# A change to a kernel

A Trainium2 kernel in raw Bass for eight cores. Each change is traced through the code before it is run; then its result is given, and at the end why.

## The inputs

From the reference program:

~~~python
D_MODEL = 1024
BATCH = 8
SEQ = 4096
DEPTH = 1
PLE_DIM = 256
D_FF = 2816
D_MIX = D_MODEL
CHUNK = 128
GM_HEADS = 4
GM_HEAD_DIM = 128
GM_WIDTH = GM_HEADS * GM_HEAD_DIM
SB_HEADS = 8
SB_HEAD_DIM = 64
SB_WIDTH = SB_HEADS * SB_HEAD_DIM
SB_BLOCK = 128
MIX_IN_WIDTH = 2 * GM_WIDTH + 3 * SB_WIDTH
EPS = 1e-6
kernel_name = "hybrid_gmlp_stickbreaking_macaron_block"
def setup_inputs(seed: int = 0) -> dict:
    key = jax.random.key(seed)
    ks = jax.random.split(key, 18)
    f32 = jnp.float32
    def nrm(k, shape, fan_in):
        return jax.random.normal(k, shape, f32) * (fan_in ** -0.5)
    def gain(k, shape):
        return jnp.ones(shape, f32) + 0.05 * jax.random.normal(k, shape, f32)
    return {
        "x": jax.random.normal(ks[0], (BATCH, SEQ, D_MODEL), f32),
        "p": jax.random.normal(ks[1], (DEPTH, BATCH, SEQ, PLE_DIM), f32),
        "ffn1_norm": gain(ks[2], (DEPTH, D_MODEL)),
        "ffn1_w_in": nrm(ks[3], (DEPTH, D_MODEL, 2 * D_FF), D_MODEL),
        "ffn1_w_out": nrm(ks[4], (DEPTH, D_FF, D_MODEL), D_FF),
        "mix_norm": gain(ks[5], (DEPTH, D_MODEL)),
        "w_mix_in": nrm(ks[6], (DEPTH, D_MODEL, MIX_IN_WIDTH), D_MODEL),
        "gmlp_v_norm": gain(ks[7], (DEPTH, GM_WIDTH)),
        "gmlp_w_s": nrm(ks[8], (DEPTH, GM_HEADS, CHUNK, CHUNK), CHUNK),
        "gmlp_b": jnp.ones((DEPTH, GM_HEADS, CHUNK), f32) + 0.1 * jax.random.normal(ks[9], (DEPTH, GM_HEADS, CHUNK), f32),
        "w_mix_out": nrm(ks[10], (DEPTH, D_MIX, D_MODEL), D_MIX),
        "ffn2_norm": gain(ks[11], (DEPTH, D_MODEL)),
        "ffn2_w_in": nrm(ks[12], (DEPTH, D_MODEL, 2 * D_FF), D_MODEL),
        "ffn2_w_out": nrm(ks[13], (DEPTH, D_FF, D_MODEL), D_FF),
        "ple_norm": gain(ks[14], (DEPTH, D_MODEL)),
        "ple_w_gate": nrm(ks[15], (DEPTH, D_MODEL, D_MODEL), D_MODEL),
        "ple_w_proj": nrm(ks[16], (DEPTH, PLE_DIM, D_MODEL), PLE_DIM),
        "final_norm": gain(ks[17], (D_MODEL,)),
    }
~~~

## The kernel

This version passes the check below. Parts that the changes do not touch are left out, as marked.

~~~python
import numpy as np
import concourse.bass as bass
import concourse.mybir as mybir
from concourse.bass_utils import run_bass_kernel_spmd
F32 = mybir.dt.float32
BF16 = mybir.dt.bfloat16
AF = mybir.ActivationFunctionType
ALU = mybir.AluOpType
D = 1024
DFF = 2816
NFF = DFF // 128
T = 512
EPS = 1e-6
RING = 12
NP = 4
NA = 3
NKV = 3
EARLY = 0.94
ENGS = ("pe", "act", "dve", "pool", "sp")
class Res:
    __slots__ = ("name", "w", "r")
    def __init__(self, name):
        self.name = name
        self.w = None
        self.r = {}
class Op:
    __slots__ = ("eng", "seq", "fn", "waits", "needed", "dma", "val")
class Sched:
    def __init__(self):
        self.q = {e: [] for e in ENGS}
        self.ncomp = {e: 0 for e in ENGS}
        self.obs = {e: {} for e in ENGS}
        self.dma_cnt = {}
    def op(self, eng, fn, reads=(), writes=(), dma=None, extra=()):
        o = Op()
        o.eng = eng
        o.fn = fn
        o.dma = dma
        o.needed = False
        o.val = 0
        waits = {}
        obs = self.obs[eng]
        def need(p):
            if p.dma is None:
                key = p.eng
                if p.eng == eng and eng == "pe" and dma is None:
                    return
            else:
                key = "dma:" + p.dma
            if obs.get(key, 0) >= p.seq:
                return
            cur = waits.get(key)
            if cur is None or cur.seq < p.seq:
                waits[key] = p
        for r in reads:
            if r.w is not None:
                need(r.w)
        for w in writes:
            if w.w is not None:
                need(w.w)
            for p in w.r.values():
                need(p)
        for p in extra:
            need(p)
        for key, p in waits.items():
            obs[key] = p.seq
            p.needed = True
        o.waits = list(waits.values())
        if dma is None:
            self.ncomp[eng] += 1
            o.seq = self.ncomp[eng]
            key = eng
        else:
            self.dma_cnt[dma] = self.dma_cnt.get(dma, 0) + 1
            o.seq = self.dma_cnt[dma]
            key = "dma:" + dma
        for r in reads:
            cur = r.r.get(key)
            if cur is None or cur.seq < o.seq:
                r.r[key] = o
        for w in writes:
            w.w = o
            w.r = {}
        self.q[eng].append(o)
        return o
    def emit(self, nc, block):
        sems = {e: nc.alloc_semaphore("s_" + e) for e in ENGS}
        dsems = {c: nc.alloc_semaphore("d_" + c) for c in self.dma_cnt}
# ... lines 89 to 94 left out
        def runner(ename):
            def f(eng):
                for o in self.q[ename]:
                    for p in o.waits:
                        if p.dma is None:
                            eng.wait_ge(sems[p.eng], p.val)
                        else:
                            eng.wait_ge(dsems[p.dma], 16 * p.seq)
                    ins = o.fn(eng)
                    if o.dma is not None:
# ... lines 105 to 113 left out
class Buf:
    __slots__ = ("ap", "res", "chan")
    def __init__(self, ap, res, chan=None):
        self.ap = ap
        self.res = res if isinstance(res, list) else [res]
        self.chan = chan
def f_mm(out, lhsT, rhs, start, stop, skip=False):
    if skip:
        return lambda e: e.matmul(out, lhsT, rhs, start=start, stop=stop, skip_group_check=True)
    return lambda e: e.matmul(out, lhsT, rhs, start=start, stop=stop)
def f_act(out, in_, func, bias=None, scale=None, accum_out=None):
    kw = {}
    if bias is not None:
        kw["bias"] = bias
    if scale is not None:
        kw["scale"] = scale
    if accum_out is not None:
        kw["accum_out"] = accum_out
    return lambda e: e.activation(out, in_, func, **kw)
def f_copy(out, in_):
    return lambda e: e.tensor_copy(out, in_)
def f_acopy(out, in_):
    return lambda e: e.activation(out, in_, AF.Copy)
def f_tt(out, in0, in1, op):
    return lambda e: e.tensor_tensor(out, in0, in1, op)
def f_ts(out, in0, s1, s2, op0, op1=None):
    if op1 is None:
        return lambda e: e.tensor_scalar(out, in0, s1, None, op0)
    return lambda e: e.tensor_scalar(out, in0, s1, s2, op0, op1)
def f_stt(out, in0, scalar, in1, op0, op1):
    return lambda e: e.scalar_tensor_tensor(out, in0, scalar, in1, op0, op1)
def f_scan(out, in0, in1, init, op0, op1):
    return lambda e: e.tensor_tensor_scan(out, in0, in1, init, op0, op1)
def f_dmat(out, in_):
    return lambda e: e.dma_start_transpose(out=out, in_=in_)
def f_memset(ap, v):
    return lambda e: e.memset(ap, v)
def f_dma(out, in_):
    return lambda e: e.dma_start(out=out, in_=in_)
def tile_unit_order():
# ... lines 154 to 168 left out
    for kp in range(4):
# ... lines 170 to 172 left out
    for kc in range(4):
        order.append(("mi_k", kc))
    for kp in range(4):
# ... lines 176 to 188 left out
def build(NT, interleave_on=True):
    nc = bass.Bass("TRN2", target_bir_lowering=False)
    S_TOK = NT * T
    def din(name, shape):
        return nc.dram_tensor(name, shape, F32, kind="ExternalInput").ap()
    order = tile_unit_order()
    NU = len(order)
    xT_d = din("xT", [D, S_TOK])
    pT_d = din("pT", [256, S_TOK])
# ... lines 198 to 203 left out
    outT_d = nc.dram_tensor("outT", [D, S_TOK], F32, kind="ExternalOutput").ap()
    uidx = {u: i for i, u in enumerate(order)}
    wscr = nc.dram_tensor("wscr", [NU, 128, 1024], BF16).ap()
    hscr = nc.dram_tensor("hscr", [NT, D, T], F32).ap()
    kvscr = nc.dram_tensor("kvscr", [NT, 128, 4096], BF16).ap()
    off = [(nc.sbuf_base + 63) // 64 * 64]
    top = nc.sbuf_top
    def salloc(name, shape, dtype, at=None):
        esz = 4 if dtype == F32 else 2
        n = 1
        for s in shape[1:]:
            n *= s
        nbytes = n * esz
        if at is None:
            o = off[0]
            off[0] += (nbytes + 63) // 64 * 64
            assert off[0] <= top, "SBUF overflow %d > %d" % (off[0], top)
        else:
            o = at
        return nc.alloc_sbuf_tensor_at(name, shape, dtype, offset=o), o
    scanm, _ = salloc("scanm", [128, 640], BF16)
    ones_bf, _ = salloc("ones_bf", [128, 128], BF16)
    ones_bf = ones_bf[:, :]
    g32, _ = salloc("g32", [128, 40], F32)
    gvg, _ = salloc("gvg", [128, 512], F32)
    bbc, _ = salloc("bbc", [128, 4, 128], F32)
    wsT, _ = salloc("wsT", [128, 4, 128], BF16)
    ssq, _ = salloc("ssq", [128, 4], F32)
    rs1, _ = salloc("rs1", [128, 4], F32)
    junk, _ = salloc("junk", [128, 4], F32)
    biasc, _ = salloc("biasc", [128, 4], F32)
    kvcur, _ = salloc("kvcur", [128, 4, 1024], BF16)
# ... lines 236 to 238 left out
    xnT, _ = salloc("xnT", [128, 8, T], BF16)
    gmo = [salloc("gmo%d" % i, [128, 4, T], BF16)[0] for i in range(2)]
    sbo, _ = salloc("sbo", [128, 4, T], BF16)
    pT, _ = salloc("pT", [128, 2, T], BF16)
    hid, scr_off = salloc("hid", [128, NFF, T], BF16)
    efb = [salloc("ef%d" % i, [128, T], F32)[0] for i in range(2)]
    upb = [salloc("up%d" % i, [128, T], F32)[0] for i in range(2)]
    sqb = [salloc("sq%d" % i, [128, T], BF16)[0] for i in range(8)]
    rrb = [salloc("rr%d" % i, [128, T], F32)[0] for i in range(2)]
    stp = [salloc("stp%d" % i, [128, T], F32)[0] for i in range(2)]
    ring = [salloc("ring%d" % i, [128, 1024], BF16)[0] for i in range(RING)]
    Pb = [salloc("P%d" % i, [128, 2, T + 1], F32)[0] for i in range(NP)]
    Ab = [salloc("A%d" % i, [128, 2, T], BF16)[0] for i in range(NA)]
    ATb = [salloc("AT%d" % i, [128, 8, T], BF16)[0] for i in range(2)]
    cst = salloc("cst", [128, 768], F32, at=scr_off)[0]
    wsm = salloc("wsm", [128, 4, 128], F32, at=scr_off + 4096)[0]
    scr_res = [Res("scr%d" % i) for i in range(NFF)]
    guT = salloc("guT", [128, 4, T], BF16, at=scr_off)[0]
    guT_res = [scr_res[i] for i in range(4)]
    gvn = salloc("gvn", [128, 4, T], BF16, at=scr_off + 4096)[0]
    gvn_res = [scr_res[4 + i] for i in range(4)]
    print("SBUF used %d of %d" % (off[0], top))
    zp = [nc.alloc_psum_tensor("zp%d" % i, [128, 1024], F32) for i in range(2)]
    hbank = [nc.alloc_psum_tensor("bank%d" % i, [128, 512], F32) for i in range(4, 8)]
    banks = [zp[0][:, 0:512], zp[0][:, 512:1024], zp[1][:, 0:512], zp[1][:, 512:1024]] + [b[:, :] for b in hbank]
    bank_res = [Res("bank%d" % i) for i in range(8)]
    R_const = Res("const")
    R_g = Res("g32")
    hT_resb = [[Res("hT%d_%d" % (i, k)) for k in range(8)] for i in range(3)]
    xnT_res = [Res("xnT%d" % k) for k in range(8)]
    gmo_res = [[Res("gmo%d_%d" % (i, k)) for k in range(4)] for i in range(2)]
    sbo_res = [Res("sbo%d" % k) for k in range(4)]
    qTb_res = [[Res("qT%d_%d" % (i, k)) for k in range(4)] for i in range(2)]
    kvcur_res = [Res("kvcur%d" % k) for k in range(4)]
    kvb_res = [Res("kvb%d" % k) for k in range(NKV)]
    kvscr_res = [Res("kvscr%d" % t) for t in range(NT)]
    hscr_res = [[Res("hscr%d_%d" % (t, g)) for g in range(4)] for t in range(NT)]
    P_res = [Res("P%d" % i) for i in range(NP)]
    A_res = [Res("A%d" % i) for i in range(NA)]
    AT_res = [[Res("AT%d_%d" % (i, b)) for b in range(4)] for i in range(2)]
    pT_res = [Res("pT%d" % k) for k in range(2)]
    ef_res = [Res("ef%d" % i) for i in range(2)]
    up_res = [Res("up%d" % i) for i in range(2)]
    sq_res = [Res("sq%d" % i) for i in range(8)]
    rr_res = [Res("rr%d" % i) for i in range(2)]
    stp_res = [Res("stp%d" % i) for i in range(2)]
    ring_res = [Res("ring%d" % i) for i in range(RING)]
    ssq_res = Res("ssq")
    rs1_res = Res("rs1")
    junk_res = Res("junk")
    misc_res = Res("misc")
    wscr_res = [Res("wscr%d" % i) for i in range(NU)]
    class DrySched:
        def op(self, *a, **k):
            return None
    class DryRing:
        def __init__(self):
            self.stream = []
        def get(self, u):
            self.stream.append(u)
            return Buf(ring[0], ring_res[0])
    counts = {}
    def program(S, rg, dry):
        class BankPool:
            def __init__(self, ids):
                self.ids = ids
                self.i = 0
            def next(self):
                b = self.ids[self.i % len(self.ids)]
                self.i += 1
                return Buf(banks[b], bank_res[b])
        allbanks = BankPool(list(range(8)))
        pools = {}
        pools["side"] = BankPool([5, 6, 7])
        def emit_copy(eng, out, in_, reads, writes):
            if eng == "act":
                S.op("act", f_acopy(out, in_), reads=reads, writes=writes)
            else:
                S.op(eng, f_copy(out, in_), reads=reads, writes=writes)
        S.op("sp", f_dma(cst[:, :], cst_d[:, :]), writes=scr_res[0:4], dma="c0")
        S.op("sp", f_dma(g32[:, :], norms_d[:, :]), writes=[R_g], dma="c1")
        S.op("sp", f_dma(gvg[:, :], gvn_d.partition_broadcast(128)), writes=[misc_res], dma="c2")
        S.op("sp", f_dma(bbc[:, :, :].rearrange("p h t -> p (h t)"), gb_d.partition_broadcast(128)), writes=[misc_res], dma="c3")
        S.op("sp", f_dma(wsm[:, :, :], gws_d[:, :, :]), writes=scr_res[4:6], dma="c4")
        S.op("dve", f_memset(ones_bf, 1.0), writes=[R_const])
        S.op("dve", f_memset(biasc[:, 0:1], 1024.0 * EPS), writes=[R_const])
        S.op("dve", f_memset(biasc[:, 1:2], 512.0 * EPS), writes=[R_const])
        S.op("dve", f_memset(biasc[:, 2:4], 1.0), writes=[R_const])
        S.op("dve", f_copy(scanm[:, :], cst[:, 128:768]), reads=scr_res[0:4], writes=[R_const])
        S.op("dve", f_ts(g32[:, :], g32[:, :], 32.0, None, ALU.mult), reads=[R_g], writes=[R_g])
        S.op("dve", f_ts(gvg[:, :], gvg[:, :], float(np.sqrt(512.0)), None, ALU.mult), reads=[misc_res], writes=[misc_res])
        for h in range(4):
            S.op("dve", f_tt(wsT[:, h, :], wsm[:, h, :], cst[:, 0:128], ALU.mult), reads=scr_res[0:6], writes=[misc_res])
        rr_i = [0]
        def square(hb, k):
            S.op("act", f_act(sqb[k][:, :], hTb[hb][:, k, :], AF.Square), reads=[hT_resb[hb][k]], writes=[sq_res[k]])
        def warm_ln():
            S.op("act", f_act(junk[:, 0:1], biasc[:, 2:3], AF.Ln), reads=[R_const], writes=[junk_res])
# ... lines 337 to 345 left out
        def norm_apply(ni, hb, k, r, out, out_res):
            S.op("dve", f_stt(out, hTb[hb][:, k, :], g32[:, ni * 8 + k:ni * 8 + k + 1], rrb[r][:, :], ALU.mult, ALU.mult),
                 reads=[hT_resb[hb][k], rr_res[r], R_g], writes=[out_res])
        def norm(ni, hb, bp, r=None):
            if r is None:
                r = norm_scale(bp)
            for k in range(8):
                norm_apply(ni, hb, k, r, xnT[:, k, :], xnT_res[k])
        def proj_group(us, src, src_res, bp):
            ws = [rg.get(u) for u in us]
            bks = [bp.next() for _ in us]
            for k in range(8):
                for w, bk in zip(ws, bks):
                    S.op("pe", f_mm(bk.ap, w.ap[:, k * 128:(k + 1) * 128], src[:, k, :], k == 0, k == 7),
                         reads=w.res + [src_res[k]], writes=bk.res)
            return bks
        pending = []
        def step_pending():
            if pending:
                try:
                    next(pending[0])
                except StopIteration:
                    pending.pop(0)
        def proj8(w, src, src_res, bank):
            for k in range(8):
                S.op("pe", f_mm(bank.ap, w.ap[:, k * 128:(k + 1) * 128], src[:, k, :], k == 0, k == 7),
                     reads=w.res + [src_res[k]], writes=bank.res)
        def ffn_gen(fi, ni, hb, bp, r=None):
            hT = hTb[hb]
            hT_res = hT_resb[hb]
            norm(ni, hb, bp, r)
            yield
            first = proj_group([("in", fi, 0, 0), ("in", fi, 0, 1), ("in", fi, 1, 0)], xnT, xnT_res, bp)
            yield
            for c in range(NFF):
                if c == 0:
                    bg, bu = first[0], first[1]
                else:
                    if c == 1:
                        bg = first[2]
                    else:
                        wg = rg.get(("in", fi, c, 0))
                        bg = bp.next()
                        proj8(wg, xnT, xnT_res, bg)
                        yield
                    wu = rg.get(("in", fi, c, 1))
                    bu = bp.next()
                    proj8(wu, xnT, xnT_res, bu)
                i = c % 2
                ef = efb[i][:, :]
                er = [ef_res[i]]
                S.op("act", f_act(ef, bg.ap, AF.Sigmoid), reads=bg.res, writes=er)
                S.op("dve", f_tt(ef, ef, bg.ap, ALU.mult), reads=er + bg.res, writes=er)
                S.op("act", f_acopy(upb[i][:, :], bu.ap), reads=bu.res, writes=[up_res[i]])
                S.op("pool", f_tt(hid[:, c, :], ef, upb[i][:, :], ALU.mult), reads=er + [up_res[i]], writes=[scr_res[c]])
                step_pending()
                yield
            while pending:
                step_pending()
            for j in range(8):
                by = bp.next()
                for piece in range(3):
                    w = rg.get(("out", fi, j, piece))
                    c0 = piece * 8
                    c1 = min(c0 + 8, NFF)
                    for c in range(c0, c1):
                        ci = c - c0
                        S.op("pe", f_mm(by.ap, w.ap[:, ci * 128:(ci + 1) * 128], hid[:, c, :], c == 0, c == NFF - 1),
                             reads=w.res + [scr_res[c]], writes=by.res)
                    if piece < 2:
                        yield
                S.op("dve", f_stt(hT[:, j, :], by.ap, 0.5, hT[:, j, :], ALU.mult, ALU.add), reads=by.res + [hT_res[j]], writes=[hT_res[j]])
                if j == 7:
                    warm_ln()
                square(hb, j)
                if j < 7:
                    yield
        def hbuf(t):
            return 0 if t == 0 else 1 if t % 2 else 2
        def load_x(ti):
            hb = hbuf(ti)
            for g in range(4):
                S.op("sp", f_dma(hTb[hb][:, 2 * g:2 * g + 2, :],
                                 xT_d[g * 256:(g + 1) * 256, ti * T:(ti + 1) * T].rearrange("(k p) t -> p k t", p=128)),
                     writes=[hT_resb[hb][2 * g], hT_resb[hb][2 * g + 1]], dma="x%d_%d" % (hb, g))
        def h_pieces(ti, g):
            return hscr[ti, g * 256:(g + 1) * 256, :].rearrange("(k p) t -> p k t", p=128)
        def spill_h(ti):
            hb = hbuf(ti)
            for g in range(4):
                S.op("sp", f_dma(h_pieces(ti, g), hTb[hb][:, 2 * g:2 * g + 2, :]),
                     reads=[hT_resb[hb][2 * g], hT_resb[hb][2 * g + 1]], writes=[hscr_res[ti][g]], dma="hs%d_%d" % (hb, g))
        def load_h(ti, hb):
            for g in range(4):
                S.op("sp", f_dma(hTb[hb][:, 2 * g:2 * g + 2, :], h_pieces(ti, g)), reads=[hscr_res[ti][g]],
                     writes=[hT_resb[hb][2 * g], hT_resb[hb][2 * g + 1]], dma="hl%d_%d" % (hb, g))
        def front_gen(ti, bp, r=None):
            for _ in ffn_gen(0, 0, hbuf(ti), bp, r):
                yield
            norm(1, hbuf(ti), bp)
            yield
        def run(gen):
            n = 0
            for _ in gen:
                n += 1
            return n
        def mix_front_gen(ti, nxt, bp):
            qT = qTb[ti % 2]
            qT_res = qTb_res[ti % 2]
            wv = []
            def u_proj(oc):
                w = rg.get(("mi_u", oc))
                bk = bp.next()
                proj8(w, xnT, xnT_res, bk)
                return lambda: S.op("act", f_act(guT[:, oc, :], bk.ap, AF.Gelu), reads=bk.res, writes=[guT_res[oc]])
            def gv_proj(tb):
                if tb == 0:
                    wv.extend(rg.get(("mi_gv", kp)) for kp in range(4))
# ... lines 464 to 468 left out
                def evac():
                    S.op("act", f_act(gvn[:, tb, :], bk.ap, AF.Gelu), reads=bk.res, writes=[gvn_res[tb]])
                    S.op("act", f_act(efb[tb % 2][:, :], gvn[:, tb, :], AF.Square, accum_out=ssq[:, tb:tb + 1]),
                         reads=[gvn_res[tb]], writes=[ef_res[tb % 2], ssq_res])
                return evac
            for grp in ((0, 1, 2), (3, 4, 5), (6, 7)):
                evacs = [u_proj(i) if i < 4 else gv_proj(i - 4) for i in grp]
                for ev in evacs:
                    ev()
                for _ in grp:
                    yield
            for qc in range(4):
                w = rg.get(("mi_q", qc))
                bk = bp.next()
                proj8(w, xnT, xnT_res, bk)
# ... lines 484 to 487 left out
            S.op("act", f_act(rs1[:, 0:4], ssq[:, 0:4], AF.Ln, bias=biasc[:, 1:2]), reads=[ssq_res, R_const], writes=[rs1_res])
            S.op("act", f_act(rs1[:, 0:4], rs1[:, 0:4], AF.Exp, scale=-0.5), reads=[rs1_res], writes=[rs1_res])
            pre_r.append(norm_scale(bp))
            for tb in range(4):
                S.op("dve", f_stt(gvn[:, tb, :], gvn[:, tb, :], rs1[:, tb:tb + 1], gvg[:, :], ALU.mult, ALU.mult),
                     reads=[gvn_res[tb], rs1_res, misc_res], writes=[gvn_res[tb]])
            yield
            for kc in range(4):
                w = rg.get(("mi_k", kc))
                bk = bp.next()
                proj8(w, xnT, xnT_res, bk)
                emit_copy("act", kvcur[:, kc, 0:512], bk.ap, bk.res, [kvcur_res[kc]])
                yield
            wv = [rg.get(("mi_v", kp)) for kp in range(4)]
            for tb in range(4):
                bk = bp.next()
                for k in range(8):
                    w = wv[k // 2]
                    S.op("pe", f_mm(bk.ap, xnT[:, k, tb * 128:(tb + 1) * 128], w.ap[:, (k % 2) * 512:(k % 2 + 1) * 512], k == 0, k == 7),
                         reads=w.res + [xnT_res[k]], writes=bk.res)
                emit_copy("act", kvcur[:, :, 512 + tb * 128:640 + tb * 128], bk.ap.rearrange("p (h d) -> p h d", h=4), bk.res, kvcur_res)
                yield
            if ti + 1 < NT:
                S.op("sp", f_dma(kvscr[ti, :, :], kvcur[:, :, :].rearrange("p h c -> p (h c)")), reads=kvcur_res, writes=[kvscr_res[ti]], dma="ks")
            for h in range(4):
                bk = bp.next()
                for tb in range(4):
                    S.op("pe", f_mm(bk.ap[:, tb * 128:(tb + 1) * 128], gvn[:, tb, h * 128:(h + 1) * 128], wsT[:, h, :], tb == 0, tb == 3),
                         reads=[gvn_res[tb], misc_res], writes=bk.res)
                ef = efb[h % 2]
                S.op("dve", f_tt(ef[:, :].rearrange("p (b t) -> p b t", b=4), bk.ap.rearrange("p (b t) -> p b t", b=4),
                                 bbc[:, h:h + 1, :].broadcast_to([128, 4, 128]), ALU.add),
                     reads=bk.res + [misc_res], writes=[ef_res[h % 2]])
                S.op("dve", f_tt(gmo[ti % 2][:, h, :], ef[:, :], guT[:, h, :], ALU.mult),
                     reads=[ef_res[h % 2], guT_res[h]], writes=[gmo_res[ti % 2][h]])
                yield
        def attention_gen(ti):
            qT = qTb[ti % 2]
            qT_res = qTb_res[ti % 2]
            items = [(hp, c) for hp in range(4) for c in range(ti, -1, -1)]
            NI = len(items)
            N = 4 * NI
            avb = Buf(banks[4], bank_res[4])
            kvs = {}
            kvn = [0]
            old = [m for m in range(NI) if items[m][1] < ti]
            def kv_load(q):
                if q >= len(old):
                    return
                m = old[q]
# ... lines 538 to 546 left out
            nextq = [NKV]
            def width(n):
                m, b = divmod(n, 4)
                return (b + 1) * 128 if items[m][1] == ti else T
            def carry(n):
# ... lines 552 to 555 left out
                else:
                    w0 = T - width(n - 4)
                    j = (n - 4) % NP
                    S.op("act", f_acopy(Pb[i][:, :, T:T + 1], Pb[j][:, :, w0:w0 + 1]), reads=[P_res[j]], writes=[P_res[i]])
            def s1(n):
                m, b = divmod(n, 4)
                hp, c = items[m]
                w0 = T - width(n)
                kv, kvr = kvs[m]
                z = zp[n % 2]
                zr = [bank_res[2 * (n % 2)], bank_res[2 * (n % 2) + 1]]
                for h in range(2):
                    S.op("pe", f_mm(z[:, h * T + w0:(h + 1) * T], qT[h * 64:(h + 1) * 64, hp, b * 128:(b + 1) * 128],
                                    kv[h * 64:(h + 1) * 64, 0:T - w0], True, True),
                         reads=kvr + [qT_res[hp]], writes=[zr[h]])
                zz = z[:, :].rearrange("p (h c) -> p h c", h=2)[:, :, w0:T]
                S.op("act", f_act(zz, zz, AF.Sigmoid, scale=-1.0), reads=zr, writes=zr)
            def s2(n):
                m, b = divmod(n, 4)
                w0 = T - width(n)
                z = zp[n % 2]
                i = n % NP
                P = Pb[i]
                for h in range(2):
                    if w0 + 128 <= T and items[m][1] == ti:
                        mk = scanm[:, 640 - (T - w0):640]
                    else:
                        mk = scanm[:, 0:T]
                    S.op("dve", f_scan(P[:, h, w0:T][:, ::-1], z[:, h * T + w0:(h + 1) * T][:, ::-1], mk[:, ::-1],
                                       P[:, h, T:T + 1], ALU.mult, ALU.max),
                         reads=[bank_res[2 * (n % 2) + h], P_res[i], R_const], writes=[P_res[i]])
                S.op("pool", f_tt(Ab[n % NA][:, :, 0:T - w0], P[:, :, w0 + 1:T + 1], P[:, :, w0:T], ALU.subtract),
                     reads=[P_res[i]], writes=[A_res[n % NA]])
            def s3(n):
                m, b = divmod(n, 4)
                w = width(n)
                A = Ab[n % NA]
                AT = ATb[m % 2]
                if w == T:
                    S.op("sp", f_dmat(AT[:, :, b * 128:(b + 1) * 128], A[:, :, :].rearrange("p h c -> p (h c)")),
                         reads=[A_res[n % NA]], writes=[AT_res[m % 2][b]], dma="t%d0" % (n % NA))
                else:
                    for h in range(2):
                        S.op("sp", f_dmat(AT[:, 4 * h:4 * h + b + 1, b * 128:(b + 1) * 128], A[:, h, 0:w]),
                             reads=[A_res[n % NA]], writes=[AT_res[m % 2][b]], dma="t%d%d" % (n % NA, h))
            def s4(m):
                hp, c = items[m]
                kv, kvr = kvs[m]
                AT = ATb[m % 2]
                for j in range(4):
                    t0 = j * 128 if c == ti else 0
                    for h in range(2):
                        S.op("pe", f_mm(avb.ap[h * 64:(h + 1) * 64, t0:T], kv[:, 512 + j * 128 + h * 64:512 + j * 128 + (h + 1) * 64],
                                        AT[:, 4 * h + j, t0:T], c == ti and j == 0, c == 0 and j == 3, skip=True),
                             reads=kvr + AT_res[m % 2], writes=avb.res)
                if c == 0:
                    S.op("dve", f_copy(sbo[:, hp, :], avb.ap), reads=avb.res, writes=[sbo_res[hp]])
                if c < ti:
                    kv_load(nextq[0])
                    nextq[0] += 1
            for n in range(N + 9):
# ... lines 617 to 625 left out
                if 0 <= n - 3 < N:
                    s3(n - 3)
                if n >= 8 and n % 4 == 0 and (n - 8) // 4 < NI:
                    s4((n - 8) // 4)
                yield
        def mix_out(ti):
            hb = hbuf(ti)
            hT = hTb[hb]
            hT_res = hT_resb[hb]
            for j in range(8):
                w = rg.get(("mo", j))
                bk = allbanks.next()
                for k in range(8):
                    src = gmo[ti % 2][:, k, :] if k < 4 else sbo[:, k - 4, :]
                    res = gmo_res[ti % 2][k] if k < 4 else sbo_res[k - 4]
                    S.op("pe", f_mm(bk.ap, w.ap[:, k * 128:(k + 1) * 128], src, k == 0, k == 7), reads=w.res + [res], writes=bk.res)
                S.op("dve", f_tt(hT[:, j, :], bk.ap, hT[:, j, :], ALU.add), reads=bk.res + [hT_res[j]], writes=[hT_res[j]])
            if ti + 1 < NT:
                spill_h(ti)
        def load_p(ti):
            for kk in range(2):
                S.op("sp", f_dma(stp[kk][:, :], pT_d[kk * 128:(kk + 1) * 128, ti * T:(ti + 1) * T]), writes=[stp_res[kk]], dma="p%d" % kk)
        def ple_gen(hb, bp, after):
            hT = hTb[hb]
            hT_res = hT_resb[hb]
            norm(3, hb, bp)
            yield
            first = proj_group([("pg", 0), ("pg", 1)], xnT, xnT_res, bp)
            yield
            for j in range(8):
                if j < 2:
                    bg = first[j]
                else:
                    wgt = rg.get(("pg", j))
                    bg = bp.next()
                    proj8(wgt, xnT, xnT_res, bg)
                    yield
                if j % 4 == 0:
                    w = rg.get(("pp", j // 4))
                bpj = bp.next()
                for kk in range(2):
                    c0 = kk * 512 + (j % 4) * 128
                    S.op("pe", f_mm(bpj.ap, w.ap[:, c0:c0 + 128], pT[:, kk, :], kk == 0, kk == 1), reads=w.res + [pT_res[kk]], writes=bpj.res)
                ef = efb[j % 2][:, :]
                er = [ef_res[j % 2]]
                S.op("act", f_act(ef, bg.ap, AF.Sigmoid), reads=bg.res, writes=er)
                S.op("dve", f_tt(ef, ef, bpj.ap, ALU.mult), reads=er + bpj.res, writes=er)
                S.op("pool", f_tt(hT[:, j, :], hT[:, j, :], ef, ALU.add), reads=er + [hT_res[j]], writes=[hT_res[j]])
                if after is not None and j < 4:
                    square(after, 2 * j)
                    square(after, 2 * j + 1)
                if after is not None and j == 5:
                    pre_r.append(norm_scale(bp))
                yield
        pre_r = []
        out_ops = []
        def final_gen(ti, hb, bp):
            for k in range(8):
                square(hb, k)
                if k % 2:
                    yield
            yield
            r = norm_scale(bp)
            yield
            for g in range(4):
                for k in (2 * g, 2 * g + 1):
                    norm_apply(4, hb, k, r, hTb[hb][:, k, :], hT_resb[hb][k])
                o = S.op("sp", f_dma(outT_d[g * 256:(g + 1) * 256, ti * T:(ti + 1) * T].rearrange("(k p) t -> p k t", p=128),
                                     hTb[hb][:, 2 * g:2 * g + 2, :]), reads=[hT_resb[hb][2 * g], hT_resb[hb][2 * g + 1]], dma="o%d" % g)
                out_ops.append(o)
                yield
        def back_gen(ti, hb, bp, after, r=None):
            load_p(ti)
            for _ in ffn_gen(1, 2, hb, bp, r):
                yield
            for kk in range(2):
                emit_copy("pool", pT[:, kk, :], stp[kk][:, :], [stp_res[kk]], [pT_res[kk]])
            for _ in ple_gen(hb, bp, after):
                yield
            pending.append(final_gen(ti, hb, bp))
        def interleave(key, ga, gb):
            if dry:
                na = run(ga)
                nb = run(gb)
                counts[key] = (na, nb)
                return
            na, nb = counts[key]
            done_b = 0
            for i, _ in enumerate(ga):
                target = int((i + 1) * nb * EARLY / na)
                while done_b < target:
                    next(gb)
                    done_b += 1
            for _ in gb:
                pass
        stages = []
        for ti in range(NT):
            st = []
            if ti + 1 < NT:
                if ti >= 2:
                    st.append(("B", ti - 2, 0))
                st.append(("F", ti + 1, hbuf(ti + 1)))
            else:
                st.append(("B", NT - 3, 0))
                st.append(("B", NT - 2, hbuf(NT - 2)))
            stages.append(st)
        side = pools["side"]
        def load_stage(stage):
            kind, t, hb = stage
            if kind == "F":
                load_x(t)
            else:
                load_h(t, hb)
        def dense_gen(ti):
            st = stages[ti]
            for i, (kind, t, hb) in enumerate(st):
                if kind == "F":
                    for _ in front_gen(t, side, pre_r.pop()):
                        yield
                else:
                    after = None
                    if i + 1 < len(st):
                        after = st[i + 1][2]
                        load_stage(st[i + 1])
                    for _ in back_gen(t, hb, side, after, pre_r.pop()):
                        yield
            if ti + 1 < NT:
                load_stage(stages[ti + 1][0])
                for _ in mix_front_gen(ti + 1, stages[ti + 1][0][2], side):
                    yield
            while pending:
                step_pending()
                yield
# ... lines 759 to 761 left out
        load_x(1)
        run(front_gen(0, allbanks))
        run(mix_front_gen(0, hbuf(1), allbanks))
        for ti in range(NT):
            interleave(("a", ti), attention_gen(ti), dense_gen(ti))
            mix_out(ti)
        last = hbuf(NT - 1)
        for k in range(8):
            square(last, k)
        run(back_gen(NT - 1, last, allbanks, None))
        while pending:
            step_pending()
        if not dry:
            S.op("sp", lambda e: e.nop(), extra=out_ops[-4:])
    dr = DryRing()
    program(DrySched(), dr, True)
    stream = dr.stream
    seen = set()
    first_occ = []
    for u in stream:
        first_occ.append(u not in seen)
        seen.add(u)
    S = Sched()
    class Ring:
        def __init__(self):
            self.consumed = 0
            self.loaded = 0
        def get(self, u):
            idx = self.consumed
            assert stream[idx] == u, (stream[idx], u)
            self.consumed += 1
            lim = min(idx + RING - 4, len(stream))
            while self.loaded < lim:
                L = self.loaded
                uu = stream[L]
                ui = uidx[uu]
                ncols = unit_cols(uu)
                sl = L % RING
                if first_occ[L]:
                    S.op("pool", f_dma(ring[sl][:, 0:ncols], wpk_d[ui, :, 0:ncols]), writes=[ring_res[sl]], dma="g%d" % sl)
                    if NT > 1:
                        S.op("sp", f_dma(wscr[ui, :, 0:ncols], ring[sl][:, 0:ncols]), reads=[ring_res[sl]], writes=[wscr_res[ui]], dma="w%d" % sl)
                else:
                    S.op("sp", f_dma(ring[sl][:, 0:ncols], wscr[ui, :, 0:ncols]), reads=[wscr_res[ui]], writes=[ring_res[sl]], dma="w%d" % sl)
                self.loaded += 1
            sl = idx % RING
            return Buf(ring[sl], ring_res[sl])
# ... lines 809 to 812 left out
_CACHE = {}
# ... lines 814 to 841 left out
def make_in_maps(inputs, NT, cores):
    f = lambda a: np.ascontiguousarray(np.asarray(a, dtype=np.float32))
    S_TOK = NT * T
# ... lines 845 to 875 left out
def kernel(**inputs):
    NT = 8
    if NT not in _CACHE:
# ... lines 879 to 881 left out
    res = run_bass_kernel_spmd(nc, in_maps, core_ids=list(range(8)))
# ... lines 883 to 885 left out
~~~

## The check

Each version is built for the chip and then run in the instruction-level simulator with its race detector on. The run must end, and the outputs must be finite and agree with the reference within bounds. A version can fail by a data race, a semaphore race, a deadlock, NaN or inf, wrong values, a read of memory that it has not written, or a refusal by the build. The simulator fills memory that was never written with NaN and refuses most reads of bytes that still belong to an earlier tile.

## Change 1, to the kernel above

~~~diff
--- before.py
+++ after.py
@@ -15,7 +15,7 @@
 NP = 4
 NA = 3
 NKV = 3
-EARLY = 0.94
+TAIL = 26.0
 ENGS = ("pe", "act", "dve", "pool", "sp")
 class Res:
     __slots__ = ("name", "w", "r")
@@ -221,7 +221,6 @@
         else:
             o = at
         return nc.alloc_sbuf_tensor_at(name, shape, dtype, offset=o), o
-    scanm, _ = salloc("scanm", [128, 640], BF16)
     ones_bf, _ = salloc("ones_bf", [128, 128], BF16)
     ones_bf = ones_bf[:, :]
     g32, _ = salloc("g32", [128, 40], F32)
@@ -245,7 +244,6 @@
     upb = [salloc("up%d" % i, [128, T], F32)[0] for i in range(2)]
     sqb = [salloc("sq%d" % i, [128, T], BF16)[0] for i in range(8)]
     rrb = [salloc("rr%d" % i, [128, T], F32)[0] for i in range(2)]
-    stp = [salloc("stp%d" % i, [128, T], F32)[0] for i in range(2)]
     ring = [salloc("ring%d" % i, [128, 1024], BF16)[0] for i in range(RING)]
     Pb = [salloc("P%d" % i, [128, 2, T + 1], F32)[0] for i in range(NP)]
     Ab = [salloc("A%d" % i, [128, 2, T], BF16)[0] for i in range(NA)]
@@ -258,9 +256,10 @@
     gvn = salloc("gvn", [128, 4, T], BF16, at=scr_off + 4096)[0]
     gvn_res = [scr_res[4 + i] for i in range(4)]
     print("SBUF used %d of %d" % (off[0], top))
-    zp = [nc.alloc_psum_tensor("zp%d" % i, [128, 1024], F32) for i in range(2)]
-    hbank = [nc.alloc_psum_tensor("bank%d" % i, [128, 512], F32) for i in range(4, 8)]
-    banks = [zp[0][:, 0:512], zp[0][:, 512:1024], zp[1][:, 0:512], zp[1][:, 512:1024]] + [b[:, :] for b in hbank]
+    zp = nc.alloc_psum_tensor("zp", [128, 1024], F32)
+    maskp = nc.alloc_psum_tensor("maskp", [128, 512], F32)
+    hbank = [nc.alloc_psum_tensor("bank%d" % i, [128, 512], F32) for i in range(3, 8)]
+    banks = [zp[:, 0:512], zp[:, 512:1024], None] + [b[:, :] for b in hbank]
     bank_res = [Res("bank%d" % i) for i in range(8)]
     R_const = Res("const")
     R_g = Res("g32")
@@ -281,7 +280,6 @@
     up_res = [Res("up%d" % i) for i in range(2)]
     sq_res = [Res("sq%d" % i) for i in range(8)]
     rr_res = [Res("rr%d" % i) for i in range(2)]
-    stp_res = [Res("stp%d" % i) for i in range(2)]
     ring_res = [Res("ring%d" % i) for i in range(RING)]
     ssq_res = Res("ssq")
     rs1_res = Res("rs1")
@@ -289,7 +287,10 @@
     misc_res = Res("misc")
     wscr_res = [Res("wscr%d" % i) for i in range(NU)]
     class DrySched:
-        def op(self, *a, **k):
+        def __init__(self):
+            self.cost = 0.0
+        def op(self, eng, *a, **k):
+            self.cost += {"pe": 0.216, "dve": 0.69}.get(eng, 0.0)
             return None
     class DryRing:
         def __init__(self):
@@ -307,9 +308,9 @@
                 b = self.ids[self.i % len(self.ids)]
                 self.i += 1
                 return Buf(banks[b], bank_res[b])
-        allbanks = BankPool(list(range(8)))
+        allbanks = BankPool([0, 1, 3, 4, 5, 6, 7])
         pools = {}
-        pools["side"] = BankPool([5, 6, 7])
+        pools["side"] = BankPool([4, 5, 6, 7])
         def emit_copy(eng, out, in_, reads, writes):
             if eng == "act":
                 S.op("act", f_acopy(out, in_), reads=reads, writes=writes)
@@ -324,7 +325,7 @@
         S.op("dve", f_memset(biasc[:, 0:1], 1024.0 * EPS), writes=[R_const])
         S.op("dve", f_memset(biasc[:, 1:2], 512.0 * EPS), writes=[R_const])
         S.op("dve", f_memset(biasc[:, 2:4], 1.0), writes=[R_const])
-        S.op("dve", f_copy(scanm[:, :], cst[:, 128:768]), reads=scr_res[0:4], writes=[R_const])
+        S.op("dve", f_copy(maskp[:, :], cst[:, 256:768]), reads=scr_res[0:4], writes=[bank_res[2]])
         S.op("dve", f_ts(g32[:, :], g32[:, :], 32.0, None, ALU.mult), reads=[R_g], writes=[R_g])
         S.op("dve", f_ts(gvg[:, :], gvg[:, :], float(np.sqrt(512.0)), None, ALU.mult), reads=[misc_res], writes=[misc_res])
         for h in range(4):
@@ -360,6 +361,14 @@
                          reads=w.res + [src_res[k]], writes=bk.res)
             return bks
         pending = []
+        deferred = []
+        def defer(fn, n):
+            deferred.append([n, fn])
+        def tick(flush=False):
+            for d in deferred:
+                d[0] -= 1
+            while deferred and (flush or deferred[0][0] <= 0):
+                deferred.pop(0)[1]()
         def step_pending():
             if pending:
                 try:
@@ -430,9 +439,8 @@
                      writes=[hT_resb[hb][2 * g], hT_resb[hb][2 * g + 1]], dma="x%d_%d" % (hb, g))
         def h_pieces(ti, g):
             return hscr[ti, g * 256:(g + 1) * 256, :].rearrange("(k p) t -> p k t", p=128)
-        def spill_h(ti):
-            hb = hbuf(ti)
-            for g in range(4):
+        def spill_h(ti, g):
+                hb = hbuf(ti)
                 S.op("sp", f_dma(h_pieces(ti, g), hTb[hb][:, 2 * g:2 * g + 2, :]),
                      reads=[hT_resb[hb][2 * g], hT_resb[hb][2 * g + 1]], writes=[hscr_res[ti][g]], dma="hs%d_%d" % (hb, g))
         def load_h(ti, hb):
@@ -527,7 +535,7 @@
             items = [(hp, c) for hp in range(4) for c in range(ti, -1, -1)]
             NI = len(items)
             N = 4 * NI
-            avb = Buf(banks[4], bank_res[4])
+            avb = Buf(banks[3], bank_res[3])
             kvs = {}
             kvn = [0]
             old = [m for m in range(NI) if items[m][1] < ti]
@@ -562,28 +570,24 @@
                 hp, c = items[m]
                 w0 = T - width(n)
                 kv, kvr = kvs[m]
-                z = zp[n % 2]
-                zr = [bank_res[2 * (n % 2)], bank_res[2 * (n % 2) + 1]]
+                zr = [bank_res[0], bank_res[1]]
+                i = n % NP
                 for h in range(2):
-                    S.op("pe", f_mm(z[:, h * T + w0:(h + 1) * T], qT[h * 64:(h + 1) * 64, hp, b * 128:(b + 1) * 128],
+                    S.op("pe", f_mm(zp[:, h * T + w0:(h + 1) * T], qT[h * 64:(h + 1) * 64, hp, b * 128:(b + 1) * 128],
                                     kv[h * 64:(h + 1) * 64, 0:T - w0], True, True),
                          reads=kvr + [qT_res[hp]], writes=[zr[h]])
-                zz = z[:, :].rearrange("p (h c) -> p h c", h=2)[:, :, w0:T]
-                S.op("act", f_act(zz, zz, AF.Sigmoid, scale=-1.0), reads=zr, writes=zr)
+                S.op("act", f_act(Pb[i][:, :, w0:T], zp[:, :].rearrange("p (h c) -> p h c", h=2)[:, :, w0:T], AF.Sigmoid, scale=-1.0),
+                     reads=zr, writes=[P_res[i]])
             def s2(n):
                 m, b = divmod(n, 4)
                 w0 = T - width(n)
-                z = zp[n % 2]
                 i = n % NP
                 P = Pb[i]
+                mk = maskp[:, w0:T][:, ::-1] if items[m][1] == ti else maskp[:, 0:1].broadcast_to([128, T])
                 for h in range(2):
-                    if w0 + 128 <= T and items[m][1] == ti:
-                        mk = scanm[:, 640 - (T - w0):640]
-                    else:
-                        mk = scanm[:, 0:T]
-                    S.op("dve", f_scan(P[:, h, w0:T][:, ::-1], z[:, h * T + w0:(h + 1) * T][:, ::-1], mk[:, ::-1],
+                    S.op("dve", f_scan(P[:, h, w0:T][:, ::-1], P[:, h, w0:T][:, ::-1], mk,
                                        P[:, h, T:T + 1], ALU.mult, ALU.max),
-                         reads=[bank_res[2 * (n % 2) + h], P_res[i], R_const], writes=[P_res[i]])
+                         reads=[P_res[i], bank_res[2]], writes=[P_res[i]])
                 S.op("pool", f_tt(Ab[n % NA][:, :, 0:T - w0], P[:, :, w0 + 1:T + 1], P[:, :, w0:T], ALU.subtract),
                      reads=[P_res[i]], writes=[A_res[n % NA]])
             def s3(n):
@@ -627,7 +631,7 @@
                     s3(n - 3)
                 if n >= 8 and n % 4 == 0 and (n - 8) // 4 < NI:
                     s4((n - 8) // 4)
-                yield
+                yield 0.2 + (width(n) / T if n < N else 1.0)
         def mix_out(ti):
             hb = hbuf(ti)
             hT = hTb[hb]
@@ -640,11 +644,10 @@
                     res = gmo_res[ti % 2][k] if k < 4 else sbo_res[k - 4]
                     S.op("pe", f_mm(bk.ap, w.ap[:, k * 128:(k + 1) * 128], src, k == 0, k == 7), reads=w.res + [res], writes=bk.res)
                 S.op("dve", f_tt(hT[:, j, :], bk.ap, hT[:, j, :], ALU.add), reads=bk.res + [hT_res[j]], writes=[hT_res[j]])
-            if ti + 1 < NT:
-                spill_h(ti)
+                if ti + 1 < NT and j % 2:
+                    defer(lambda g=j // 2: spill_h(ti, g), 5)
         def load_p(ti):
-            for kk in range(2):
-                S.op("sp", f_dma(stp[kk][:, :], pT_d[kk * 128:(kk + 1) * 128, ti * T:(ti + 1) * T]), writes=[stp_res[kk]], dma="p%d" % kk)
+            S.op("pool", f_dma(pT[:, :, :], pT_d[:, ti * T:(ti + 1) * T].rearrange("(k p) t -> p k t", p=128)), writes=pT_res, dma="p")
         def ple_gen(hb, bp, after):
             hT = hTb[hb]
             hT_res = hT_resb[hb]
@@ -690,34 +693,46 @@
             for g in range(4):
                 for k in (2 * g, 2 * g + 1):
                     norm_apply(4, hb, k, r, hTb[hb][:, k, :], hT_resb[hb][k])
+                defer(lambda g=g: store_out(ti, hb, g), 3)
+                yield
+        def store_out(ti, hb, g):
                 o = S.op("sp", f_dma(outT_d[g * 256:(g + 1) * 256, ti * T:(ti + 1) * T].rearrange("(k p) t -> p k t", p=128),
                                      hTb[hb][:, 2 * g:2 * g + 2, :]), reads=[hT_resb[hb][2 * g], hT_resb[hb][2 * g + 1]], dma="o%d" % g)
                 out_ops.append(o)
-                yield
         def back_gen(ti, hb, bp, after, r=None):
             load_p(ti)
             for _ in ffn_gen(1, 2, hb, bp, r):
                 yield
-            for kk in range(2):
-                emit_copy("pool", pT[:, kk, :], stp[kk][:, :], [stp_res[kk]], [pT_res[kk]])
             for _ in ple_gen(hb, bp, after):
                 yield
             pending.append(final_gen(ti, hb, bp))
-        def interleave(key, ga, gb):
+        def interleave(key, ga, gb, mid):
             if dry:
-                na = run(ga)
-                nb = run(gb)
-                counts[key] = (na, nb)
+                wa = list(ga)
+                c0 = S.cost
+                wb = []
+                for _ in gb:
+                    wb.append(S.cost - c0)
+                mid()
+                counts[key] = (sum(wa), wb)
                 return
-            na, nb = counts[key]
-            done_b = 0
-            for i, _ in enumerate(ga):
-                target = int((i + 1) * nb * EARLY / na)
-                while done_b < target:
+            ta, wb = counts[key]
+            early = max(0.5, 1.0 - TAIL / wb[-1])
+            na = 0.0
+            nb = 0
+            for w in ga:
+                na += w
+                while nb < len(wb) and wb[nb] < na / ta * wb[-1] * early:
                     next(gb)
-                    done_b += 1
-            for _ in gb:
-                pass
+                    tick()
+                    nb += 1
+            for q, _ in enumerate(gb):
+                tick()
+                if q == 4:
+                    mid()
+                    mid = None
+            if mid is not None:
+                mid()
         stages = []
         for ti in range(NT):
             st = []
@@ -732,6 +747,7 @@
         side = pools["side"]
         def load_stage(stage):
             kind, t, hb = stage
+            tick(True)
             if kind == "F":
                 load_x(t)
             else:
@@ -763,18 +779,20 @@
         run(front_gen(0, allbanks))
         run(mix_front_gen(0, hbuf(1), allbanks))
         for ti in range(NT):
-            interleave(("a", ti), attention_gen(ti), dense_gen(ti))
-            mix_out(ti)
+            interleave(("a", ti), attention_gen(ti), dense_gen(ti), lambda: mix_out(ti))
+        tick(True)
         last = hbuf(NT - 1)
         for k in range(8):
             square(last, k)
         run(back_gen(NT - 1, last, allbanks, None))
         while pending:
             step_pending()
+        tick(True)
         if not dry:
             S.op("sp", lambda e: e.nop(), extra=out_ops[-4:])
+    program(DrySched(), DryRing(), True)
     dr = DryRing()
-    program(DrySched(), dr, True)
+    program(DrySched(), dr, False)
     stream = dr.stream
     seen = set()
     first_occ = []
~~~

### Trace

1. The diff in order.
- `EARLY` gives way to `TAIL = 26.0`.
- `scanm` and `stp` leave SBUF.
- PSUM becomes `zp` (banks 0, 1), `maskp` (bank 2) and `bank3`..`bank7`; `banks[2]` is None.
- `DrySched` adds up a cost of 0.216 per PE op and 0.69 per DVE op.
- `allbanks` becomes [0,1,3,4,5,6,7] and side becomes [4,5,6,7].
- The mask copy goes to `maskp`.
- `defer`/`tick` are added.
- `spill_h` works per piece g.
- `avb` moves to bank 3.
- `s1` writes its sigmoid into `Pb[i]`; `s2` scans it in place against `maskp`.
- `attention_gen` yields weights.
- `mix_out` defers its spills; `load_p` becomes one Pool DMA into `pT`; output stores are deferred.
- `interleave` calls `mid` (that is, `mix_out`) at q == 4 of the tail.
- `load_stage` flushes, and a second dry pass builds the stream.

2. PSUM and operands. 2+1+5 = 8 banks, so PSUM is exactly full. `f_copy(maskp[:, :], cst[:, 256:768])` is a DVE fp32 write, which the Trainium skill's PSUM page permits. The scan has in0 in SBUF, in1 in PSUM and out in SBUF, so one tensor input comes from PSUM and the limit holds. `pT` is loaded with an F32 to BF16 cast from the Pool queue, where casting DMAs are allowed. SBUF shrinks.

3. Mask indices. The old diagonal slice `scanm[:, 640-(T-w0):640]` is scanm column 128+w0 onward. `maskp` column x is scanm column 128+x, so `maskp[:, w0:T]` is the same slice. Old off-diagonal items used scanm 0..511, and the new ones repeat scanm column 128, which lies in that range. The two agree if that range is constant, which `_consts` decides; its lines are left out.

4. Bank 2 after set-up. Is it written again? Neither pool contains 2, `avb` is 3 and `zp` is 0 and 1. It is only read, and only by DVE.

5. P buffers. `s1(n)` writes `P_res[n % 4]`, waiting for the readers of n-4. `carry(n)` copies column w0 of `Pb[(n-4)%NP]`, which with NP = 4 is that same buffer. If `carry(n)` is emitted after `s1(n)`, it copies a sigmoid instead of the running product. The loop's call order is left out, so this stays open.

6. Deferred transfers. Can a buffer be overwritten before its deferred spill or store? `load_stage` calls `tick(True)` before `load_x`/`load_h`, so those reads are recorded first. Tile 0's spill of hT buffer 0 precedes `load_h(0, 0)`. The final stores of buffer 0 precede the next `load_h(.., 0)`. The end also flushes. No loss here.

7. Does `kvcur` survive until attention has read it? The tail of `mix_front_gen`, in cost: four k steps 4 x 1.728 = 6.912, four v steps 6.912, four gate steps 4 x (0.864 + 1.38) = 8.976. Their sum is 22.8. Attention-time steps must complete below W - 26, while k0 completes at W - 21.07. No k or v copy is emitted during attention, so the diagonal items read the right keys.

8. Where does `mid` fall for ti = 0..6? Taking `norm_scale` as 8 matmuls, the gvn step costs 1.728 + 2.76 = 4.49, so the step before it ends at W - 27.3 and has run. The tail is q0 = gvn, q1..q4 = k0..k3. `mix_out` follows k3, before the four `mi_v` gets, with k3 already evacuated. If the unseen q lines left one more step, `mid` would follow k2, also clean.

9. ti = 7 has no `mix_front_gen`. Its stages are B(5,0) and B(6,2), then the `while pending` loop. `final_gen` costs 8 x 0.69 = 5.52 plus X for `norm_scale`. The body of `norm_scale` is left out; eight ones-matmuls over `sqb` with an ACT Ln/Exp give X = 1.728, so 7.248. In `ple_gen` after the first `proj_group`: j = 0 and 1 cost 2 x 0.432 + 2 x 0.69 = 2.244. Each j >= 2 costs 1.728 at the first yield and 1.122 at the second, six times 2.85 = 17.1. In total 7.248 + 19.344 = 26.592.

10. The step ending with `first = proj_group(...)` completes at W - 26.59 and is below the target. j0 completes at W - 25.47 and is not. Hence q0 = end of j0, q1 = end of j1, q2 = j2 projection, q3 = end of j2, q4 = j3 projection. `mid()` runs right after `proj8(wgt, xnT, xnT_res, bg)` and its `yield` for j = 3, before `AF.Sigmoid` of `bg`.

11. What is live there? `bg` is one of banks 4..7. `mix_out(7)` takes `allbanks.next()` eight times over seven banks, so every bank of the pool is written, `bg`'s included. `Res` adds ordering waits but preserves no value. On resuming, `f_act(ef, bg.ap, AF.Sigmoid)` reads a mix-out sum instead of the gate.

12. The ring suffers also. `w = rg.get(("pp", 0))` was taken at j = 0 with index p. Then pg2 = p+1, pg3 = p+2 and mo0..mo7 = p+3..p+10. A get at idx loads up to idx+7, so the get at p+5 (mo2) loads p+12 into slot p % 12, the one holding `pp 0`. The j = 3 projection then multiplies by another unit's weights. Waits order the load after earlier reads, so no race is reported, and the data are finite.

13. Sensitivity to X. With X between 2.26 and 3.38 (one DVE op more), `mid` would follow the end of j3 and neither value would be live. The set-up (`biasc` = 1024*EPS, gains times 32) fits Ln then Exp on ACT, as the printed `rs1` pair does, so a DVE op is less likely.

14. Size. Channels 384..511 of tile 6 get a gate and projection term of ordinary size from wrong operands. The residual is finite, and the final norm passes the error into `outT`.

15. Other paths. The second dry pass and the real pass run the same interleaving from `counts`, so the stream assertion holds. Queues come from one program order with waits only on earlier ops, so no cycle forms. Deferred `out_ops` are complete after `tick(True)`.

16. Forecast: the fault met first is a value fault. In the last interleave `mix_out` enters a half-done PLE step, overwriting its PSUM gate and held ring weights. It holds on every schedule once the costs are as counted; the unseen `norm_scale` is the main doubt. The open carry order could only add wrong values.

Verdict before the run: it gives wrong values (chance of passing: 27 in 100).

### Result

The version failed with a data race.

~~~text
PsumBankConflict: PSUM bank conflict (core 0): Activation READ(bank7) and the earlier DVE READ(bank7) both use PSUM bank 7, partitions 0-31, and nothing orders them: the earlier instruction is DVE instruction #2141 and engine Activation is only synchronized with DVE instructions through #2136.
Prior Instruction I-28385 : DVE TensorTensor out=[dt.float32@hT1_59_set+2048:[[4096, 128], [1, 512]]] in=[dt.float32@bank7_set:[[512, 128], [1, 512]], dt.float32@hT1_59_set+2048:[[4096, 128], [1, 512]]] op=AluOpType.add  update:S[s_dve]++1
Current Instruction I-23928 : ACT Activation out=[dt.float32@ef1_68_set:[[512, 128], [1, 512]]] in=[dt.float32@bank7_set:[[512, 128], [1, 512]], 0, 1, 0] func=ActivationFunctionType.Sigmoid  update:S[s_act]++1
~~~

## Trying a fix

Steps 10 and 11 found it. `hT1` is tile 7's buffer, the DVE add (#2141) belongs to `mix_out(7)`, and the Sigmoid into `ef1` is PLE's odd j reading `bg` in bank7. Two reads get no mutual wait from `Res`. The `q == 4` call must not split `ple_gen`.

~~~diff
--- before.py
+++ after.py
@@ -729,5 +729,5 @@
             for q, _ in enumerate(gb):
                 tick()
-                if q == 4:
+                if q == 4 and key[1] + 1 < NT:
                     mid()
                     mid = None
~~~

For tiles 0 to 6 `mix_out` stays after k3, with no gate bank or ring unit held. For tile 7 the existing `if mid is not None` runs it after PLE and `final_gen`, so `bg` and `pp` units survive. Both later passes take the same branch, so the stream agrees. The remaining risk is a value fault hidden until now: the unseen order of `carry` and `s1`, which share one `Pb` buffer. Chance of passing: 75 in 100.

The patched version passed the check.

The pass confirms that `mix_out(7)` inside the PLE step was the fault, and that the `carry` order left open did not fail the check. The patched version was not run on a chip. It cures the fault: neither `bg` nor a held ring unit is live at the call. It gives up the last tile's overlap of `mix_out` with PLE and `final_gen`. Another place, not tried, would be a call in the tail once `pending` is non-empty. That `mix_out` falls after k3 for tiles 0 to 6 rests on step 8's count, which takes the left-out `norm_scale` as eight matmuls.

## Why change 1 failed

The deciding rule is on the Trainium skill's PSUM page: two engines on one bank and quadrant must be ordered, reads included. `op` calls `need` only on `r.w` for reads, so the DVE add and the sigmoid were unordered. A chip is harmed: the gate value is lost on every schedule, and overlapping reads can raise `PSUM_COLLISION`. Before the change `mix_out` ran after the interleave, with no `bg` live.

The trace in hindsight. Steps 9 to 11 located the place exactly. A DVE count agrees, taking no DVE op in `norm_scale` (the doubt of step 13) or in the other left-out lines: 11 set-up + 368 front + 96 mix-front + 1184 attention + 56 mix-out + 372 for backs 0..5 + 49 for back 6 through j = 2 gives 2136, so the reported add is the fifth, j = 4.

Step 11 is true as far as it goes, but stopped at the lost value without comparing the two readers of the bank. Step 16 went wrong: it named a value fault as the one met first, and the race was met first. It was assumed that the tracked waits order every access. The printed `for r in reads: if r.w is not None: need(r.w)` orders a reader after the last writer only, and the Trainium skill's PSUM page names ScalarE-read with VectorE-read as a collision.

Step 12's "no race is reported" is sound for the ring slot but was left standing for the whole case. The ring fault itself holds on recount: the get at p+5 loads p+12 into the slot of `pp 0` (not run separately). The patched version does not have it, since for the last tile `mix_out` runs after the PLE chunks.

To carry over. When a block is moved into a half-finished generator step that holds a PSUM bank, check the new readers against the old holder's reader on another engine: a tracker that orders reads only after writes adds no wait between two reads of that bank with no write between them.
